# A change to a kernel

A Trainium2 kernel in raw Bass. Each change is traced through the code before it is run; then its result is given, and at the end why.

## The inputs

From the reference program:

~~~python
D_MODEL = 1024
BATCH = 1
SEQ = 256
DEPTH = 1
PLE_DIM = 256
EPS = 1e-6
ROPE_THETA = 10000.0
MOBA_HEADS = 8
MOBA_HEAD_DIM = 64
MOBA_BLOCK = 256
MOBA_TOPK = 3
MOBA_Q_CHUNK = 16
MOBA_WIDTH = MOBA_HEADS * MOBA_HEAD_DIM
MLA_HEADS = 8
MLA_Q_LORA = 256
MLA_KV_LORA = 128
MLA_NOPE_DIM = 64
MLA_ROPE_DIM = 32
MLA_V_DIM = 64
MLA_QK_DIM = MLA_NOPE_DIM + MLA_ROPE_DIM
MLA_WIDTH = MLA_HEADS * MLA_V_DIM
MLA_Q_BLOCK = 128
N_EXPERTS = 32
TOP_K = 4
D_EXPERT = 1024
SWIGLU_LIMIT = 7.0
SWIGLU_ALPHA = 1.702
EXPERT_ROW_BLOCK = 128
IN_SPLITS = (MOBA_WIDTH, MOBA_WIDTH, MOBA_WIDTH, MLA_Q_LORA, MLA_KV_LORA, MLA_ROPE_DIM, D_MODEL, D_MODEL)
D_IN = 3 * MOBA_WIDTH + MLA_Q_LORA + MLA_KV_LORA + MLA_ROPE_DIM + 2 * D_MODEL
CHUNK = 64
N_MEM = 256
MEM_HEADS = 4
MEM_HEAD_DIM = D_MODEL // MEM_HEADS
MIX_WIDTH = D_MODEL
HG_WIDTH = MIX_WIDTH // 2
HG_HEADS = 4
HG_HEAD_DIM = HG_WIDTH // HG_HEADS
SB_WIDTH = MIX_WIDTH - HG_WIDTH
SB_HEADS = 8
SB_BLOCK = 128
D_FF = 2816
def setup_inputs(seed=0):
    out = dict(first_inputs(seed))
    for name, value in second_inputs(seed + 1).items():
        if name != "x":
            out[name + "_2"] = value
    return out
def setup_inputs(seed=0):
    import zlib
    import numpy as np
    out = dict(_drawn_inputs(seed))
    spreads = {}
    factors = {'moba_q_norm': 3.197,
     'moba_k_norm': 4.007,
     'mla_q_lat_norm': 8.0,
     'mla_kv_lat_norm': 4.194,
     'mla_q_norm': 3.175,
     'mla_k_norm': 4.929,
     'b_gate_up': 8.0,
     'b_down': 8.0,
     'g_ple': 8.0,
     'ffn1_norm_2': 7.203,
     'mix_norm_2': 3.469,
     'hg_gnorm_2': 8.0,
     'sb_gnorm_2': 29.698,
     'mem_q_norm_2': 8.0,
     'mem_kv_norm_2': 8.0,
     'ffn2_norm_2': 22.838}
    for name, (base, spread) in spreads.items():
        noise = np.random.default_rng([zlib.crc32(name.encode()), seed]).standard_normal(out[name].shape)
        drawn = base * np.exp(spread * noise) if base else spread * noise
        out[name] = __import__('jax').numpy.asarray(drawn.astype(out[name].dtype))
    for name, factor in factors.items():
        out[name] = (out[name] * factor).astype(out[name].dtype)
    return out
~~~

## The kernel

This version passes the check below. Parts that the changes do not touch are left out, as marked.

~~~python
from contextlib import ExitStack
from typing import NamedTuple
import numpy as np
import concourse.bass as bass
from concourse import mybir
F32 = mybir.dt.float32
F32R = mybir.dt.float32r
BF16 = mybir.dt.bfloat16
I32 = mybir.dt.int32
ALU = mybir.AluOpType
ACT = mybir.ActivationFunctionType
AXX = mybir.AxisListType.X
S, D, EPS = 256, 1024, 1e-6
# ... lines 14 to 28 left out
    for half, cc, cs in ((32, C_RC, C_RS), (16, C_MC, C_MS)):
# ... lines 30 to 73 left out
        self.parts, self.of = [], {}
        add = self.add
# ... lines 76 to 108 left out
        for x, c0 in (("hv", 1024), ("hg", 1536)):
# ... lines 110 to 118 left out
    def add(self, key, parts, expert=-1, split=True):
        self.of[key] = [len(self.parts) + i for i in range(len(parts))]
# ... lines 121 to 130 left out
        self.slot, self.after, self.load_n = ({} for _ in range(3))
# ... lines 132 to 137 left out
class Count:
    def __init__(self, name, sem, known):
        self.name, self.sem, self.known, self.new = name, sem, known, {}
        self.last = None
    def stage(self, name):
        self.at, self.n = self.sem(f"{self.name}_{name}_done"), 0
    def now(self, *keys):
        self.n += 1
        for k in keys:
            assert k not in self.new, k
            self.new[k] = (self.at, self.n)
        self.last = self.at, self.n
        return self.at, 1
# ... lines 151 to 161 left out
def build(nc, d, out, known):
    plan = Plan()
    parts, of = plan.parts, plan.of
    with ExitStack() as ctx:
# ... lines 166 to 179 left out
        (x_t,) = place("xres", 2 * D, F32)
        xr_t, xr32 = place("xr", 4 * D, F32R, F32)
# ... lines 182 to 191 left out
        PS = ctx.enter_context(nc.psum_tensor("PS", [128, 8, 512], F32))
# ... lines 193 to 218 left out
        def rows(w, k0, nk, c0, n):
            return w[k0 * 128:(k0 + nk) * 128, c0:c0 + n].rearrange("(k p) n -> p k n", p=128)
        stat_at = [0]
        def stats(n):
            o = stat_at[0]
            stat_at[0] += n
            assert stat_at[0] <= 640
            return stat[:, o:o + n]
# ... lines 227 to 232 left out
        def hi(i):
            return held(ring_r, i, SLOT // 2)
        def lo(i):
            return held(ring_r, i, 0)
        def chunks(v, i):
            return v.rearrange("p (k n) -> p k n", k=parts[i].k)
        pe, act, dve, pool = (Count(n, sem, known.get(n)) for n in ("pe", "act", "dve", "pool"))
        def ready(i):
            if not parts[i].split:
                return loaded[plan.slot[i]], plan.load_n[i]
            return (dve if plan.on_vector(i) else pool)["lo", i]
        (x_in0, x_in1, id_in, colv_in, rowv_in, tables_in, hm_in, bgu_in, bd_in, wr_in, p_in, mem_in, final_in, out_done) = (
            sem(n + "_loaded") for n in ("x0", "x1", "ident", "colv", "rowv", "tables", "hm", "b_gu", "b_down",
                                         "w_router", "p", "mem", "final_norm", "out"))
# ... lines 247 to 249 left out
        tail = of["down", NE - 1][1]
# ... lines 251 to 257 left out
        xs = W(12096, 2, D)
        rx = stats(2)
# ... lines 260 to 275 left out
        s1 = PS[:, 0:4, :].rearrange("p b (j k) -> p (b j) k", j=2)
        s0 = PS[:, 4:6, :].rearrange("p b (j k) -> p (b j) k", j=4)
        yv = PS[:, 6:8, :].rearrange("p b (j q) -> p (b j) q", j=2)
        rc = bc(C(C_RC, 64).rearrange("p (h e) -> p h e", h=2), [128, 2, 16, 32], 2)
        rs = bc(C(C_RS, 64).rearrange("p (h e) -> p h e", h=2), [128, 2, 16, 32], 2)
        mc = bc(C(C_MC, 32).rearrange("p (h e) -> p h e", h=2), [128, 2, 8, 16], 2)
        ms = bc(C(C_MS, 32).rearrange("p (h e) -> p h e", h=2), [128, 2, 8, 16], 2)
        ss_a, ss_l, ss_b = stats(32), stats(4), stats(32)
        ss_q, ss_k = ss_b[:, 0:16], ss_b[:, 16:32]
# ... lines 285 to 292 stand in the diff
        PGr, PGr4 = R32(8192, 2, 256), R32(8192, 2, 4, 64)
        PGb = [B16(8704 + 512 * i, 2, 4, 128) for i in range(2)]
        PW = [R32(9728 + 256 * i, 256) for i in range(2)]
        gm, sg, uc = W(10240, 512), W(10752, 512), W(11264, 512)
        hh = gm
        HT = W(11776, 4, 128)
        YRh, YRl = R32(12288, 512), R32(12800, 512)
        BGU, R0, BD, WR = 20288, 15360, 16512, 17536
# ... lines 301 to 306 left out
        m8, nmx, sm_r = W(R0 + 400, 2, 8), stats(2), stats(2)
# ... lines 308 to 310 left out
        cs = stats(2)
# ... lines 312 to 322 left out
        normed = W(0, 2, D)
        KT, VM = 19968, 17920
        kT, vm = W(KT, 8, 256), W(VM, 2, 1024)
        mem, mem_sq, mT = W(14336, D), W(KT, D), xT
        pp = W(0, 2, 1024)
        hT = (R32(6144, 22, 256), R32(6144 + 5632, 22, 256))
# ... lines 329 to 350 left out
        lb, om, mxx, eb = stats(4), stats(4), stats(4), stats(4)
        ss_hg, ss_sb = stats(8), stats(16)
# ... lines 353 to 357 left out
        mixed = W(2048, 2, D)
        SBS = 64 ** -0.5
# ... lines 360 to 379 left out
        final_g = W(KT, 1024)
        m_mx, m_sm = [stats(2) for _ in range(4)], [stats(2) for _ in range(4)]
# ... lines 382 to 389 left out
        def tensor(e):
            def turn_pair(src, c0, m, bank, key):
                for c in range(m):
                    for h in range(2):
                        o = PS[:, bank, c * 256 + h * 128:c * 256 + h * 128 + 128]
                        t = e.transpose(o, src[:, h, (c0 + c) * 128:(c0 + c + 1) * 128], ident)
                t.then_inc(*pe.now(key))
            def tok(lT, of_w, h, o, key, chunk=None, nk=8):
                kper = nk // len(of_w)
                hs = slice(h * 128, (h + 1) * 128)
                for k in range(nk):
                    i, kk = of_w[k // kper], k % kper
                    if h == 0 and kk == 0:
                        e.wait_ge(*ready(i))
                    if chunk is not None and k % 2 == 0:
                        e.wait_ge(*dve[chunk, k // 2])
                    whi, wlo = chunks(hi(i), i), chunks(lo(i), i)
                    e.matmul(o, lT[0][:, k, hs], whi[:, kk, :], start=k == 0, stop=False, skip_group_check=True)
                    e.matmul(o, lT[0][:, k, hs], wlo[:, kk, :], start=False, stop=False, skip_group_check=True)
                    t = e.matmul(o, lT[1][:, k, hs], whi[:, kk, :], start=False, stop=k == nk - 1, skip_group_check=True)
                t.then_inc(*pe.now(key, *[("w", i) for i in of_w if h == 1]))
            def tok_part(lT, of_w, part, h, o, key, waits=()):
# ... lines 412 to 415 left out
                whi, wlo = chunks(hi(i), i), chunks(lo(i), i)
                for kk in range(nk):
                    k = part * nk + kk
                    if waits and kk % 2 == 0:
                        e.wait_ge(*waits[kk // 2])
                    if h == 0 and i == 0:
                        e.wait_ge(*dve["lo", 0, kk])
                    last = k == nk * len(of_w) - 1
                    e.matmul(o, lT[0][:, k, hs], whi[:, kk, :], start=k == 0, stop=False, skip_group_check=True)
                    e.matmul(o, lT[0][:, k, hs], wlo[:, kk, :], start=False, stop=False, skip_group_check=True)
                    t = e.matmul(o, lT[1][:, k, hs], whi[:, kk, :], start=False, stop=last, skip_group_check=True)
                t.then_inc(*pe.now(*([key] if last else [(key, part)]), *([("w", i)] if h else [])))
            def feat(rT, i, bank, key, chunk=None):
                e.wait_ge(*ready(i))
                whi, wlo = chunks(hi(i), i), chunks(lo(i), i)
                for j in range(2):
                    js, o = slice(j * 128, (j + 1) * 128), PS[:, bank, j * 256:(j + 1) * 256]
                    for k in range(8):
                        if chunk is not None and j == 0 and k % 2 == 0:
# ... lines 435 to 645 left out
            def logits(k):
                e.wait_ge(*(dve if k // 2 % 2 else act)["hT", k // 2, k % 2])
# ... lines 648 to 678 left out
            def gather(g, i, bank):
                e.wait_ge(*dve["PG", g])
                for c in range(2):
                    for h in range(2):
                        for z, half in enumerate((hnh, hnl)):
                            t = e.matmul(PS[:, bank, c * 256:(c + 1) * 256], half[:, h, 256 * i + c:256 * i + 256:2],
# ... lines 685 to 696 left out
            def gate_up(n):
# ... lines 698 to 703 left out
                for bank, c0 in ((BG, 0), (BU, DE)):
                    for hf in range(2):
                        e.matmul(PS[hf * 64:hf * 64 + 64, bank, :], one_e, bgub[0:96, c0 + hf * 512:c0 + hf * 512 + 512],
# ... lines 707 to 713 left out
                for kp in range(4):
                    if n == 0 and kp < 3:
                        gather(0, kp + 1, first_gathers[kp + 1])
                    w = of["gate_up", n][kp]
                    e.wait_ge(*ready(w))
                    if i == 0:
                        e.wait_ge(*dve["XG", g, kp])
                    for kk in range(2):
                        for bank, c0 in ((BG, 0), (BU, DE)):
                            for hf in range(2):
                                t = e.matmul(PS[hf * 64:hf * 64 + 64, bank, :],
                                             XG[g % 2][:, 2 * kp + kk, i * 64:(i + 1) * 64],
                                             chunks(raw(w), w)[:, kk, c0 + hf * 512:c0 + hf * 512 + 512], start=False,
                                             stop=kp == 3 and kk == 1, skip_group_check=True)
                    t.then_inc(*pe.now(("w", w), *([("gu", n)] if kp == 3 else [])))
            def beside(n):
# ... lines 730 to 732 left out
                if n in MEM_T:
                    j = MEM_T.index(n)
                    e.wait_ge(*dve["mem_n", j // 2])
                    for c in range(4):
                        k = 4 * (j % 2) + c
                        t = e.transpose(PS[:, BM, c * 128:(c + 1) * 128], mem[:, k * 128:(k + 1) * 128], ident)
# ... lines 739 to 750 left out
            def down(n):
                for kp in range(2):
                    if kp:
                        beside(n + 1)
                    w = of["down", n][kp]
                    if w != tail:
                        e.wait_ge(*ready(w))
                    for kk in range(4):
                        if w == tail:
                            e.wait_ge(*((tail_in[kk], 16) if kk < 3 else ready(w)))
                        for dh in range(2):
                            t = e.matmul(PS[dh * 64:dh * 64 + 64, BDN, :], HT[:, kk, kp * 64:kp * 64 + 64],
                                         chunks(raw(w), w)[:, kk, dh * 512:(dh + 1) * 512], start=kp == 0 and kk == 0,
                                         stop=kp == 1 and kk == 3, skip_group_check=True)
                    t.then_inc(*pe.now(("w", w), *([("dn", n)] if kp == 1 else [])))
            def combine(n):
                e.wait_ge(*dve["YR", n])
                for half in (YRh, YRl):
                    for h in range(2):
                        for dh in range(2):
                            p0 = dh * 64
                            t = e.matmul(PS[:, BY + 2 * h + dh, :], PW[n % 2][p0:p0 + 64, h * 128:(h + 1) * 128],
                                         half[p0:p0 + 64, :], start=False, stop=False, skip_group_check=True)
# ... lines 774 to 787 stand in the diff
                e.wait_ge(o_bias, 16)
                e.transpose(PS[:, 5, 0:16], obr, ident[0:16, 0:16]).then_inc(o_pe, 1)
                for j in range(8):
                    e.wait_ge(o_dma[j % 2], 32 * (j // 2 + 1))
                    e.wait_ge(o_v, 2 + 5 * j)
                    for i in range(2):
                        for k in range(8):
                            m = e.matmul(PS[:, 4, i * 256:(i + 1) * 256], ob[j % 2][:, i, k, :], hT32[:, k, :],
                                         start=k == 0, stop=k == 7)
                    m.then_inc(o_pe, 1)
                e.wait_ge(o_v, 2 + 5 * 8)
                for j in range(4):
                    e.wait_ge(o_dma[j % 2], 128 + 16 * (j // 2 + 1))
                    for kk in range(2):
                        for h in range(2):
                            for nb in range(2):
                                m = e.matmul(PS[:, 4 + 2 * h + nb, :], oh[:, 2 * j + kk, h * 128:(h + 1) * 128],
                                             ob2[j % 2][:, kk, nb * 512:(nb + 1) * 512],
                                             start=(j == 0 and kk == 0), stop=(j == 3 and kk == 1))
# ... lines 807 to 819 left out
            for n in range(NE):
# ... lines 821 to 830 left out
                if n == 1:
# ... lines 832 to 836 left out
                    for h in range(2):
                        for dh in range(2):
                            e.matmul(PS[:, BY + 2 * h + dh, :], cT[:, h * 128:(h + 1) * 128], bd[:, dh * 512:(dh + 1) * 512],
                                     start=True, stop=False, skip_group_check=True)
                if n:
                    e.wait_ge(*act["PW", n])
                    e.wait_ge(*dve["cs", n])
                    down(n - 1)
# ... lines 845 to 855 left out
                if n + 1 < NE:
                    if n:
                        e.wait_ge(*dve["YR", n - 1])
# ... lines 859 to 865 left out
            down(NE - 1)
            combine_last()
            pe.stage("ple")
# ... lines 869 to 876 left out
            for part in range(2):
                for h in range(2):
                    tok_part(xT, of["ple_gate", 0], part, h, PS[:, h, :], ("ple", 0, h),
                             [dve["pleT", 2 * part + i] for i in range(2)] if h == 0 else ())
            def ple_last(part, h):
                tok_part(xT, of["ple_gate", 1], part, h, PS[:, 2 + h, :], ("ple", 1, h))
            for part, h in ((0, 0), (0, 1), (1, 0)):
                ple_last(part, h)
            def ffn(f, xT):
                for blk in range(1, 11):
                    for x in ("gate", "up"):
                        if blk == 1 and x == "up":
                            e.wait_ge(*dve[f + "N", 3])
                        if blk == 2 and x == "up":
                            e.wait_ge(*act[f, "silu", 0])
                            e.wait_ge(*dve[f, "hT", 0])
                        if blk > 2:
                            e.wait_ge(*(act[f, "silu", blk - 2] if x == "gate" else dve[f, "hT", blk - 2]))
                        feat_halves(xT, of[f, x, blk][0], ffn_bank(x, blk), (f, x, blk),
                                    f + "N" if blk == 1 and x == "gate" else None)
                e.wait_ge(*dve[f, "hT", 9])
                e.wait_ge(*act[f, "silu", 10])
                for kp in range(9):
                    w = of[f, "down", kp][0]
                    e.wait_ge(*ready(w))
                    e.wait_ge(*dve[f, "hT", kp])
                    for kk, h in ((0, 0), (0, 1), (1, 0), (1, 1)):
                        c, hs = 2 * kp + kk, slice(h * 128, (h + 1) * 128)
                        for q, (z, half) in enumerate(((0, hi(w)), (0, lo(w)), (1, hi(w)))):
                            for nb in range(2):
                                t = e.matmul(PS[:, 4 + 2 * h + nb, :], hT[z][:, c, hs],
                                             chunks(half, w)[:, kk, nb * 512:(nb + 1) * 512], start=c == 0 and q == 0,
                                             stop=False, skip_group_check=True)
                    t.then_inc(*pe.now(("w", w)))
            def ffn_last(f, h, nb, end=False):
                hs = slice(h * 128, (h + 1) * 128)
                for kp in (9, 10):
                    w = of[f, "down", kp][0]
                    if h + nb == 0:
                        e.wait_ge(*ready(w))
                        e.wait_ge(*dve[f, "hT", kp])
                    for kk in range(2):
                        for z, half in ((0, hi(w)), (0, lo(w)), (1, hi(w))):
                            t = e.matmul(PS[:, 4 + 2 * h + nb, :], hT[z][:, 2 * kp + kk, hs],
                                         chunks(half, w)[:, kk, nb * 512:(nb + 1) * 512], start=False,
                                         stop=kp == 10 and kk == 1 and z == 1, skip_group_check=True)
# ... lines 923 to 928 stand in the diff
            pe.stage("ffn1")
            ffn("ffn1", xT)
            for nb, h in ((0, 0), (0, 1), (1, 0)):
                ffn_last("ffn1", h, nb)
            into("mix", 0, "mixT", mix_xT, [(of["qf", 2 + c][0], 4 + c, ("qf", 2 + c)) for c in range(2)],
                 lambda: ffn_last("ffn1", 1, 1, True), 7)
            pe.stage("mix")
            for c in range(2):
# ... lines 937 to 1037 left out
            def out_product(kh, nb, h):
# ... lines 1039 to 1042 left out
                for kk in range(4):
                    k = 4 * kh + kk
                    if nb == 0 and h == 0 and kk % 2 == 0:
                        e.wait_ge(*dve["mixedT", k // 2])
                    whi, wlo = chunks(hi(w), w), chunks(lo(w), w)
                    e.matmul(o, xT[0][:, k, hs], whi[:, kk, :], start=k == 4, stop=False, skip_group_check=True)
                    e.matmul(o, xT[0][:, k, hs], wlo[:, kk, :], start=False, stop=False, skip_group_check=True)
                    t = e.matmul(o, xT[1][:, k, hs], whi[:, kk, :], start=False, stop=k == 3, skip_group_check=True)
# ... lines 1051 to 1061 left out
            into("mem", 0, "mem_qT", oT, [(of["mem_q", c][0], 4 + c, ("mem_q", c)) for c in range(2)],
# ... lines 1063 to 1086 left out
            e.wait_ge(*act["RS", "mem"])
# ... lines 1088 to 1097 left out
            mem_values(1)
            mem_turn(3)
            mem_values(2)
            mem_values(3)
            def mem_out(b, h):
                tok(oT, of["mem_o", b], h, PS[:, 2 * b + h, :], ("mem_o", b, h), "oT" if b + h == 0 else None)
            for b, h in ((0, 0), (0, 1), (1, 0)):
                mem_out(b, h)
# ... lines 1106 to 1114 stand in the diff
                while made[0] <= i:
                    j = made[0]
                    made[0] += 1
                    if parts[j].split:
                        e.wait_ge(loaded[plan.slot[j]], plan.load_n[j])
                        e.copy(hi(j), raw(j)).then_inc(*act.now(("hi", j)))
            def turned(dst, i, bank, name, from_t, key):
                e.wait_ge(*pe[from_t])
                for c in range(2):
                    t = e.activation(dst[0][:, 2 * i + c, :], PS[:, bank, c * 256:(c + 1) * 256], ACT.Identity,
                                     scale=gain(name, 2 * i + c))
                    t.then_inc(*act.now((key, i, c)))
            def squares(name, h, nb, junk=None):
                e.wait_ge(*dve["x_" + name, h, nb])
                e.activation((normed if junk is None else junk)[:, h, nb * 512:(nb + 1) * 512], x[:, h, nb * 512:(nb + 1) * 512], ACT.Square,
                             accum_out=SUMS[name][:, 2 * h + nb:2 * h + nb + 1]).then_inc(*act.now(("sq_" + name, h, nb)))
            def root(name, h, ss):
                e.wait_ge(*dve["ms_" + name, h])
                e.activation(ss[:, h:h + 1], ss[:, h:h + 1], ACT.Sqrt).then_inc(*act.now(("root_" + name, h)))
            def exps(a, scale):
                e.wait_ge(*dve[a, "max1"])
                for o in range(8):
                    e.activation(P1[:, o, :], s1[:, o, :], ACT.Exp, bias=mx_s[a][:, o:o + 1], scale=scale if a == "moba" else rq[:, o:o + 1],
                                 accum_out=sm_s[a][:, o:o + 1]).then_inc(*act.now((a, "exp1", o)))
                e.wait_ge(*dve[a, "max0"])
                for o in range(8):
                    e.activation(P0[:, o, :], s0[:, o, :], ACT.Exp, bias=mx_s[a][:, 8 + o:9 + o], scale=scale if a == "moba" else rq[:, 8 + o:9 + o],
                                 accum_out=sm_s[a][:, 8 + o:9 + o]).then_inc(*act.now((a, "exp0", o)))
# ... lines 1143 to 1157 left out
            def squares_x(h, x_in):
                e.wait_ge(x_in, 16)
                e.activation(xs[:, h, :], x[:, h, :], ACT.Square,
                             accum_out=rx[:, h:h + 1]).then_inc(*act.now(("sq_xs", h)))
            def times_rx(o, ps, h, key):
                e.activation(o, ps, ACT.Identity, scale=rx[:, h:h + 1]).then_inc(*act.now(key))
# ... lines 1164 to 1169 left out
            for k in range(parts[0].k):
                e.copy(chunks(hi(0), 0)[:, k, :], chunks(raw(0), 0)[:, k, :]).then_inc(*act.now(("hi", 0, k)))
# ... lines 1172 to 1176 left out
            e.activation(rx, rx, ACT.Sqrt).then_inc(*act.now("root_x"))
# ... lines 1178 to 1184 left out
            e.activation(W(SC, 32, 64), qk3, ACT.Square).then_inc(*act.now("sq_a"))
            hi_to(7)
            e.wait_ge(*dve["ms_a"])
            e.activation(ss_a, ss_a, ACT.Sqrt).then_inc(*act.now("root_a"))
# ... lines 1189 to 1194 left out
            for i, (c0, c1) in enumerate(((0, 256), (256, 384))):
                for h in range(2):
                    e.activation(lat[:, h, c0:c1], cc[:, h, c0:c1], ACT.Square,
                                 accum_out=ss_l[:, 2 * i + h:2 * i + h + 1]).then_inc(*act.now(("sq_l", i, h)))
            for i in range(2):
                e.wait_ge(*dve["ms_l", i])
                e.activation(ss_l[:, 2 * i:2 * i + 2], ss_l[:, 2 * i:2 * i + 2], ACT.Sqrt).then_inc(*act.now(("root_l", i)))
# ... lines 1202 to 1206 left out
            for h in range(2):
                e.wait_ge(*pe["gate", 0, h])
                e.activation(gates[:, h, 0:512], PS[:, 6 + h, :], ACT.Sigmoid,
                             scale=rx[:, h:h + 1]).then_inc(*act.now(("gate", 0, h)))
# ... lines 1211 to 1221 left out
            e.activation(W(SC, 16, 96), qb, ACT.Square).then_inc(*act.now("sq_qb"))
            hi_to(15)
            e.wait_ge(*dve["k_pe"])
            e.activation(W(SC + 1536, 16, 96), kb, ACT.Square).then_inc(*act.now("sq_kb"))
# ... lines 1226 to 1230 left out
            e.activation(ss_b, ss_b, ACT.Sqrt).then_inc(*act.now("root_b"))
            for h in range(2):
                e.wait_ge(*pe["gate", 2, h])
                e.activation(gates[:, h, 1024:1536], PS[:, 6 + h, :], ACT.Sigmoid,
                             scale=rx[:, h:h + 1]).then_inc(*act.now(("gate", 2, h)))
# ... lines 1236 to 1266 left out
            e.activation(table_out, ident[:, 0:1], ACT.Sqrt).then_inc(*act.now("table0"))
# ... lines 1268 to 1274 left out
            def x_chunks(i):
                e.wait_ge(*pe["x_t", i])
                for c in range(2):
                    e.activation(hT32[:, 2 * i + c, :], PS[:, 4 + i, c * 256:c * 256 + 256], ACT.Identity,
                                 scale=gain("g_ffn", 2 * i + c)).then_inc(*act.now(("hT", i, c)))
# ... lines 1280 to 1284 left out
            e.activation(rn, rn, ACT.Sqrt).then_inc(*act.now("root_out"))
            x_chunks(2)
            e.wait_ge(*dve["factor_out"])
            for h in range(2):
                e.activation(hnh[:, h, :], x[:, h, :], ACT.Identity, scale=rn[:, h:h + 1]).then_inc(*act.now(("hnh", h)))
# ... lines 1290 to 1292 left out
            for h in range(2):
                e.activation(coef[:, h, :], lgx[:, h, 0:32], ACT.Exp, bias=nmx[:, h:h + 1]).then_inc(*act.now(("coef", h)))
# ... lines 1295 to 1299 left out
            def rows_out(n):
                e.wait_ge(*pe["dn", n])
                e.copy(YRh, PS[:, BDN, :]).then_inc(*act.now(("YR", n)))
            def spilled(n):
                e.wait_ge(o_go["act"], 1)
                e.sem_clear(o_go["act"])
                for j in range(8):
                    e.wait_ge(o_v, 2 + 5 * j + 1)
                    e.activation(osg, ogm, ACT.Sigmoid, scale=1.702).then_inc(o_a, 1)
# ... lines 1309 to 1316 left out
            def memory_norm(h):
                e.wait_ge(mem_in, 16 * (h + 1))
                e.activation(mem_sq, mem, ACT.Square, accum_out=ss_of["mem_s"][:, h:h + 1]).then_inc(*act.now(("sq_mem_s", h)))
# ... lines 1320 to 1342 left out
            for n in range(NE):
# ... lines 1344 to 1349 left out
                e.activation(sg, gm, ACT.Sigmoid, scale=1.702).then_inc(*act.now(("sg", n)))
# ... lines 1351 to 1375 left out
            e.activation(rp, rp, ACT.Sqrt).then_inc(*act.now("root_after"))
            hi_to(of["ple_gate", 1][1])
            e.wait_ge(*dve["factor_after"])
            def ple_gate(b, h):
                e.wait_ge(*pe["ple", b, h])
                e.activation(PS[:, 2 * b + h, :], PS[:, 2 * b + h, :], ACT.Sigmoid,
                             scale=rp[:, h:h + 1]).then_inc(*act.now(("ple", b, h)))
            def factor_root(name):
                e.wait_ge(*dve["ms_" + name])
                e.activation(ss_of[name], ss_of[name], ACT.Sqrt).then_inc(*act.now("root_" + name))
# ... lines 1386 to 1405 left out
            e.activation(table_out, ident[:, 0:1], ACT.Sqrt).then_inc(*act.now("table2"))
# ... lines 1407 to 1413 left out
            def ffn(f):
                for blk in range(11):
# ... lines 1416 to 1430 left out
                    e.copy(hT[0][:, 2 * blk:2 * blk + 2, :],
                           two(PS[:, 1, :]) if blk == 0 else ffn_halves("up", blk)[0]).then_inc(*act.now((f, "hT", blk)))
                if f == "ffn1":
# ... lines 1434 to 1436 left out
                    e.activation(notb[:, :], nge, ACT.Identity, scale=1e30).then_inc(*act.now("notb"))
                e.activation(table_out, ident[:, 0:1], ACT.Sqrt).then_inc(*act.now(f + "_table"))
# ... lines 1439 to 1462 left out
            def sq_copy(c, bank):
                e.wait_ge(*pe["sqk", c])
                e.activation(sq_[:, 2 * c:2 * c + 2, :], PS[:, bank, :].rearrange("p (c t) -> p c t", c=2), ACT.Identity,
                             scale=SBS).then_inc(*act.now(("sqk", c)))
# ... lines 1467 to 1475 left out
            def sb_exp(g):
# ... lines 1477 to 1482 left out
                e.activation(l, l, ACT.Exp, scale=-1.0).then_inc(*act.now(("sb_exp", g)))
            def sb_ln(g):
                l, m, z = sb_views(g)
                e.wait_ge(*act["sb_exp", g])
                e.activation(l, l, ACT.Ln, bias=1.0).then_inc(*act.now(("sb_ln", g)))
# ... lines 1488 to 1554 left out
            e.activation(W(EEO, 16, 64), so16, ACT.Square).then_inc(*act.now("sq_sb"))
            table(ACT.Sqrt, "table_sqrt")
            hi_to(of["out2", 0][0])
            e.wait_ge(*dve["ms_sb"])
            e.activation(ss_sb, ss_sb, ACT.Sqrt).then_inc(*act.now("root_sb"))
            table(ACT.Silu, "table_silu2")
            tok_copy("hg", 1)
            table(ACT.Sqrt, "table_sqrt2")
# ... lines 1563 to 1565 left out
            e.activation(W(EO, 8, 128), PS[:, 0:2, :].rearrange("p h (g d) -> p (h g) d", g=4),
                         ACT.Square).then_inc(*act.now("sq_hg"))
            e.wait_ge(*dve["ms_hg"])
            e.activation(ss_hg, ss_hg, ACT.Sqrt).then_inc(*act.now("root_hg"))
# ... lines 1570 to 1573 left out
            for h in range(2):
                squares("mem", h, 0)
            for i in range(2):
                turned(oT, i, i, "mem_q_norm_2", ("mem_qT", i), "mem_qT")
            for h in range(2):
                squares("mem", h, 1)
            factor_root("mem")
# ... lines 1581 to 1583 left out
            factor_row("mem", 6)
            act.stage("memory")
            def mem_exps(hd):
                e.wait_ge(*dve["mem_max", hd])
                for h in range(2):
                    e.activation(m_P[:, 2 * hd + h, :], m_s[:, 2 * hd + h, :], ACT.Exp, bias=m_mx[hd][:, h:h + 1], scale=m_scale,
                                 accum_out=m_sm[hd][:, h:h + 1]).then_inc(*act.now(("mem_exp", hd, h)))
# ... lines 1591 to 1610 left out
            table(ACT.Sqrt, "table4")
            hi_to(of["mem_o", 1][1] + 1)
            for h in range(2):
                squares("ffn2", h, 0)
# ... lines 1615 to 1617 left out
            for h in range(2):
                squares("ffn2", h, 1)
            factor_root("ffn2")
            for i in (2, 3):
                turned(xT, i, 4 + i, "ffn2_norm_2", ("ffn2T", i), "ffn2T")
            hi_to(of["mem_o", 1][1] + 4)
            factor_row("ffn2", 2)
            renormed("ffn2", 4, xT2)
# ... lines 1626 to 1634 stand in the diff
                while made[0] <= i:
                    j = made[0]
                    made[0] += 1
                    if parts[j].split and plan.on_vector(j):
                        e.wait_ge(*act["hi", j])
                        e.tensor_tensor(lo(j), raw(j), hi(j).bitcast(F32), ALU.subtract).then_inc(*dve.now(("lo", j)))
            def turned(dst, i, bank, name, key):
                e.wait_ge(*act[key, i, 1])
# ... lines 1643 to 1651 left out
            def mean_square(ss, n, key):
                e.tensor_scalar(ss, ss, 1.0 / n, EPS, ALU.mult, ALU.add).then_inc(*dve.now(key))
            def inverse(ss, root):
                e.wait_ge(*act[root])
                e.reciprocal(ss, ss).then_inc(*dve.now(("inv", root)))
                e.wait_ge(*dve.last)
            def normalize(name, h, ss, src, dst, key, sums=None):
                if sums is None:
                    e.wait_ge(*act["sq_" + name, h])
                else:
                    e.wait_ge(*act["sq_" + sums, h, 1])
                    e.tensor_tensor(ss[:, h:h + 1], SUMS[sums][:, 2 * h:2 * h + 1], SUMS[sums][:, 2 * h + 1:2 * h + 2],
                                    ALU.add).then_inc(*dve.now(("sum_" + name, h)))
                    e.wait_ge(*dve.last)
                mean_square(ss[:, h:h + 1], D, ("ms_" + name, h))
                inverse(ss[:, h:h + 1], ("root_" + name, h))
                e.tensor_scalar(dst[:, h, :], src[:, h, :], ss[:, h:h + 1], None, ALU.mult).then_inc(*dve.now((key, h)))
            def head_squares(ss, v, g, dd, o, key):
# ... lines 1670 to 1672 left out
                e.tensor_reduce(ss, sq, AXX, ALU.add).then_inc(*dve.now((key, "sum")))
# ... lines 1674 to 1683 left out
            def masked_max(a, scale):
# ... lines 1685 to 1687 left out
                for n, part, of_part, c0 in (("1", s1[:, :, 128:256], s1, 0), ("0", s0, s0, 8)):
                    e.tensor_tensor(part, part, cm, ALU.add).then_inc(*dve.now((a, "mask" + n)))
                    e.wait_ge(*dve.last)
                    e.tensor_reduce(mx[:, c0:c0 + 8], of_part, AXX, ALU.max).then_inc(*dve.now((a, "top" + n)))
                    e.wait_ge(*dve.last)
                    m = mx[:, c0:c0 + 8]
                    if a == "moba":
                        t = e.tensor_scalar(m, m, -scale, None, ALU.mult)
                    else:
                        t = e.scalar_tensor_tensor(out=m, in0=m, scalar=-1.0, in1=rq[:, c0:c0 + 8], op0=ALU.mult, op1=ALU.mult)
                    t.then_inc(*dve.now((a, "max" + n)))
            def token_factor(rn, sums, key):
                e.tensor_tensor(rn, sums[:, 0:4:2], sums[:, 1:4:2], ALU.add).then_inc(*dve.now("sum_" + key))
                e.wait_ge(*dve.last)
                mean_square(rn, D, "ms_" + key)
                e.wait_ge(*act["root_" + key])
                e.reciprocal(rn, rn).then_inc(*dve.now("factor_" + key))
            def probs(a, n):
                c0, p = (0, P1) if n else (8, P0)
                sm = sm_s[a][:, c0:c0 + 8]
                e.wait_ge(*act[a, f"exp{n}", 7])
                e.reciprocal(sm, sm).then_inc(*dve.now((a, "inv", n)))
# ... lines 1710 to 1721 left out
            for k in range(parts[0].k):
                e.wait_ge(*act["hi", 0, k])
                e.tensor_tensor(chunks(lo(0), 0)[:, k, :], chunks(raw(0), 0)[:, k, :], chunks(hi(0), 0)[:, k, :].bitcast(F32),
                                ALU.subtract).then_inc(*dve.now(("lo", 0, k)))
# ... lines 1726 to 1730 left out
            mean_square(rx, D, "ms_x")
            e.wait_ge(*act["root_x"])
            e.reciprocal(rx, rx).then_inc(*dve.now("rx"))
# ... lines 1734 to 1737 left out
            mean_square(ss_a, 64, "ms_a")
            lo_to(7)
            inverse(ss_a, "root_a")
# ... lines 1741 to 1748 left out
            for i, (n, last) in enumerate(((256, 1), (128, 1))):
                e.wait_ge(*act["sq_l", i, 1])
                mean_square(ss_l[:, 2 * i:2 * i + 2], n, ("ms_l", i))
            lo_to(8)
            for i in range(2):
                inverse(ss_l[:, 2 * i:2 * i + 2], ("root_l", i))
            for h in range(2):
                for i, (c0, c1) in enumerate(((0, 256), (256, 384))):
                    t = e.tensor_scalar(lat[:, h, c0:c1], cc[:, h, c0:c1], ss_l[:, 2 * i + h:2 * i + h + 1], None, ALU.mult)
# ... lines 1758 to 1864 left out
            for p0, key in ((0, "bias_1"), (64, "bias_2")):
                e.wait_ge(*act["bias_1", 64] if p0 else act["bias_hi"])
                e.tensor_tensor(bgu[p0:96, :], bgu[p0:96, :], bgub[p0:96, :], ALU.subtract).then_inc(*dve.now((key, "rest")))
# ... lines 1868 to 1871 left out
            def x_chunks(i):
                e.wait_ge(*pe["x_t", i])
                for c in range(2):
                    e.tensor_scalar(hT32[:, 2 * i + c, :], PS[:, 4 + i, c * 256:c * 256 + 256], gain("g_ffn", 2 * i + c), None,
                                    ALU.mult).then_inc(*dve.now(("hT", i, c)))
# ... lines 1877 to 1884 left out
            def normed_rest(h, c0, c1, key):
                e.wait_ge(*act["hnh", h])
                e.scalar_tensor_tensor(out=hnl[:, h, c0:c1], in0=x[:, h, c0:c1], scalar=rn[:, h:h + 1],
                                       in1=hnh[:, h, c0:c1].bitcast(F32), op0=ALU.mult, op1=ALU.subtract).then_inc(*dve.now(key))
# ... lines 1889 to 1924 left out
            def rows_rest(n):
                e.wait_ge(*act["YR", n])
                e.tensor_tensor(YRl, PS[:, BDN, :], YRh.bitcast(F32), ALU.subtract).then_inc(*dve.now(("YR", n)))
# ... lines 1928 to 1960 left out
            def memory_norm(h):
                ss = ss_of["mem_s"][:, h:h + 1]
# ... lines 1963 to 1965 left out
                e.tensor_scalar(mem, mem, ss, None, ALU.mult).then_inc(*dve.now(("mem_n", h)))
# ... lines 1967 to 1988 left out
            e.reciprocal(sm_r, sm_r).then_inc(*dve.now("coef_i"))
# ... lines 1990 to 2048 left out
            def ple_out(b, h):
                o, r, q = x[:, h, b * 512:(b + 1) * 512], pp[:, h, b * 512:(b + 1) * 512], PS[:, 2 * b + h, :]
                e.wait_ge(*act["ple", b, h])
# ... lines 2052 to 2089 left out
            def lower_bound():
# ... lines 2091 to 2097 left out
                e.reciprocal(eb, eb).then_inc(*dve.now("lb_inv"))
# ... lines 2099 to 2102 left out
            def ffn(f):
                for blk in range(11):
# ... lines 2105 to 2123 left out
                    e.wait_ge(*act[f, "hT", blk])
                    e.wait_ge(*dve.last)
                    hv, lv = (z[:, 2 * blk:2 * blk + 2, :] for z in hT)
                    e.tensor_tensor(lv, u, hv.bitcast(F32), ALU.subtract).then_inc(*dve.now((f, "hT", blk)))
# ... lines 2128 to 2132 left out
            def ffn_out(f, after, h, nb):
                residual(after, h, nb, 4 + 2 * h + nb, (f, "down", h, nb), 0.5)
# ... lines 2135 to 2249 left out
            def out_norm(what, v, ss, s2, dst, dd, key):
                e.wait_ge(*act["sq_" + what])
                e.tensor_reduce(ss, s2, AXX, ALU.add).then_inc(*dve.now("sum_" + what))
                e.wait_ge(*dve.last)
                mean_square(ss, dd, "ms_" + what)
                inverse(ss, "root_" + what)
                e.tensor_tensor(dst, v, bc(ss, [128, 1024 // dd, dd], 2), ALU.mult).then_inc(*dve.now(key))
# ... lines 2257 to 2269 left out
            for nb, h in ((0, 0), (0, 1), (1, 0)):
                residual("mem", h, nb, 4 + 2 * nb + h, ("out2", nb, h))
            for i in range(2):
                turned(oT, i, i, "mem_q_norm_2", "mem_qT")
            residual("mem", 1, 1, 7, ("out2", 1, 1))
            factor("mem")
# ... lines 2276 to 2288 left out
            def mem_probs(hd):
                P = m_P[:, 2 * hd:2 * hd + 2, :]
                e.wait_ge(*act["mem_exp", hd, 1])
                e.reciprocal(m_sm[hd], m_sm[hd]).then_inc(*dve.now(("mem_inv", hd)))
# ... lines 2293 to 2298 left out
            e.wait_ge(*act["RS", "mem"])
# ... lines 2300 to 2317 left out
            for h in range(2):
                residual("ffn2", h, 0, h, ("mem_o", 0, h))
            lo_to(of["mem_o", 1][1] + 1)
            residual("ffn2", 0, 1, 2, ("mem_o", 1, 0))
            for i in range(2):
                turned(xT, i, 4 + i, "ffn2_norm_2", "ffn2T")
            residual("ffn2", 1, 1, 3, ("mem_o", 1, 1))
            lo_to(of["mem_o", 1][1] + 2)
            factor("ffn2")
            for i in (2, 3):
                turned(xT, i, 4 + i, "ffn2_norm_2", "ffn2T")
            lo_to(of["mem_o", 1][1] + 3)
            renormed("ffn2", 4, "ffn2_norm_2", xT2, "ffn2N")
            dve.stage("ffn2")
# ... lines 2332 to 2347 stand in the diff
            def lo_to(i):
                while made[0] <= i:
                    j = made[0]
                    made[0] += 1
                    if parts[j].split and not plan.on_vector(j):
                        e.wait_ge(*act["hi", j])
                        e.tensor_tensor(lo(j), raw(j), hi(j).bitcast(F32), ALU.subtract).then_inc(*pool.now(("lo", j)))
            pool.stage("split")
# ... lines 2356 to 2370 left out
            e.dma_start(mem, d["mem_2"][0:128, :]).then_inc(mem_in, 16)
            for g in range(NE // 4):
# ... lines 2373 to 2382 left out
                if g == 2:
                    e.wait_ge(*pe["beside", MEM_T[1]])
                    e.dma_start(mem, d["mem_2"][128:256, :]).then_inc(mem_in, 16)
            lo_to(of["ple_gate", 0][0])
            e.wait_ge(*pe["mem_scores", 3])
            e.dma_start(final_g, d["final_norm_2"].to_broadcast([128, D])).then_inc(final_in, 16)
        def sync(e):
# ... lines 2390 to 2392 left out
            def load_to(i):
                while made[0] <= i:
# ... lines 2395 to 2397 left out
                    if plan.after[j] is not None:
                        e.wait_ge(*pe["w", plan.after[j]])
                    if p.name in PACKED:
                        src = w[p.c0 // p.n].rearrange("p (k n) -> p k n", k=p.k)
                    elif p.expert < 0:
                        src = rows(w, p.k0, p.k, p.c0, p.n)
                    else:
                        src = w[p.expert][p.k0 * 128:(p.k0 + p.k) * 128, :].rearrange("(p k) n -> p k n", p=128)
                    if j == tail:
                        for k in range(3):
                            e.dma_start(chunks(raw(j), j)[:, k, :], src[:, k, :]).then_inc(tail_in[k], 16)
                        e.dma_start(chunks(raw(j), j)[:, 3, :], src[:, 3, :]).then_inc(loaded[plan.slot[j]], 16)
                    else:
                        e.dma_start(chunks(raw(j), j), src).then_inc(loaded[plan.slot[j]], 16)
            load_to(of["down", CHECK - 2][1] + NS)
# ... lines 2413 to 2429 left out
            e.wait_ge(*dve["counts"])
            most = e.value_load(cnt[0:1, 32:33], min_val=0, max_val=S)
            with e.If(most > CAP):
                e.wait_ge(*pe["comb", CHECK - 2])
                with e.Fori(0, NE) as n:
                    m = e.value_load(cnt[0:1, bass.ds(n, 1)], min_val=0, max_val=S)
                    with e.If(m > CAP):
                        spilled(n)
# ... lines 2438 to 2445 stand in the diff
            block.vector(vector)
            block.scalar(scalar)
            block.gpsimd(gpsimd)
        return {c.name: c.table() for c in (pe, act, dve, pool)}
def kernel(**inputs):
    import concourse.bacc as bacc
    from concourse.bass_utils import run_bass_kernel_spmd
    a = {k: np.asarray(v) for k, v in inputs.items()}
# ... lines 2454 to 2466 left out
    arrays["final_norm_2"] = np.ascontiguousarray(a["final_norm_2"].reshape(1, D))
    arrays["colv"] = np.ascontiguousarray(np.concatenate([a[n].reshape(-1, 128).T for n, _ in COLV], axis=1))
    arrays["rowv"] = np.ascontiguousarray(np.concatenate([a[n].reshape(1, -1) for n, _ in ROWV], axis=1))
    known = {}
    for _ in range(2):
# ... lines 2472 to 2474 left out
        out = nc.dram_tensor("out_0", (S, D), F32, kind="ExternalOutput").ap()
        known = build(nc, d, out, known)
    r = run_bass_kernel_spmd(nc, [{f"in_{n}": v for n, v in arrays.items()}], core_ids=[0])
    return r.results[0]["out_0"].reshape(1, S, D)
~~~

## The check

Each version is built for the chip and then run in the instruction-level simulator with its race detector on. The run must end, and the outputs must be finite and agree with the reference within bounds. A version can fail by a data race, a semaphore race, a deadlock, NaN or inf, wrong values, a read of memory that it has not written, or a refusal by the build. The simulator fills memory that was never written with NaN and refuses most reads of bytes that still belong to an earlier tile.

## Change 1, to the kernel above

~~~diff
--- before.py
+++ after.py
@@ -285,8 +285,12 @@
         mx_s, sm_s = {n: stats(16) for n in ("moba", "mla")}, {n: stats(16) for n in ("moba", "mla")}
         rq = stats(16)
         table_out, tables_out = stats(1), stats(12)
-        SUMS = {n: stats(4) for n in ("out", "after", "ple", "mix", "mem", "ffn2", "final")}
+        SUMS = {n: stats(4) for n in ("out", "after", "ple", "mix", "mem", "ffn2")}
         ss_of = {n: stats(2) for n in ("out", "after", "mem_s", "ple", "mix", "mem", "ffn2", "final")}
+        final_root = stats(2)
+        fs = stats(5)
+        FINAL = [[(512 * i, 512, fs[:, i:i + 1]) for i in range(2)],
+                 [(0, 512, fs[:, 2:3]), (512, 256, fs[:, 3:4]), (768, 256, fs[:, 4:5])]]
         hT32 = W(18240, 8, 256)
         hnl, hnh, rn = R32(0, 2, D), R32(2048, 2, D), ss_of["out"]
         XG = [W(4096, 8, 256), W(6144, 8, 256)]
@@ -774,14 +778,15 @@
                 t.then_inc(*pe.now(("comb", n)))
             def combine_last():
                 n = NE - 1
-                e.wait_ge(*dve["YR", n])
-                for dh in range(2):
-                    for h in range(2):
-                        p0 = dh * 64
-                        for half in (YRh, YRl):
+                for half in (YRh, YRl):
+                    e.wait_ge(*(act if half is YRh else dve)["YR", n])
+                    for dh in range(2):
+                        for h in range(2):
+                            p0 = dh * 64
                             t = e.matmul(PS[:, BY + 2 * h + dh, :], PW[n % 2][p0:p0 + 64, h * 128:(h + 1) * 128],
                                          half[p0:p0 + 64, :], start=False, stop=half is YRl, skip_group_check=True)
-                        t.then_inc(*pe.now(("y", h, dh)))
+                            if half is YRl:
+                                t.then_inc(*pe.now(("y", h, dh)))
             def spilled(n):
                 e.wait_ge(o_go["pe"], 1)
                 e.sem_clear(o_go["pe"])
@@ -923,6 +928,16 @@
                     if end and kp == 9:
                         t.then_inc(*pe.now(("w", w)))
                 t.then_inc(*pe.now((f, "down", h, nb), *([("w", w)] if end else [])))
+            def ffn_end(f):
+                for c in range(2):
+                    for kp in (9, 10):
+                        w = of[f, "down", kp][0]
+                        for kk in range(2):
+                            for z, half in ((0, hi(w)), (0, lo(w)), (1, hi(w))):
+                                t = e.matmul(PS[:, 7, c * 256:(c + 1) * 256], hT[z][:, 2 * kp + kk, 128:256],
+                                             chunks(half, w)[:, kk, 512 + c * 256:768 + c * 256], start=False,
+                                             stop=kp == 10 and kk == 1 and z == 1, skip_group_check=True)
+                    t.then_inc(*pe.now((f, "end", c)))
             def ffn_two(f):
                 return [(of[f, x, 0][0], i, (f, x, 0)) for i, x in enumerate(("gate", "up"))]
             into("ple", 4, "ffn1T", xT2, ffn_two("ffn1"), lambda: ple_last(1, 1), 2)
@@ -1106,9 +1121,9 @@
             into("ffn2", 4, "ffn2T", xT, ffn_two("ffn2"), lambda: mem_out(1, 1), 2)
             pe.stage("ffn2")
             ffn("ffn2", xT2)
-            for h in range(2):
-                for nb in range(2):
-                    ffn_last("ffn2", h, nb)
+            for h, nb in ((0, 0), (0, 1), (1, 0)):
+                ffn_last("ffn2", h, nb)
+            ffn_end("ffn2")
         def scalar(e):
             made = [0]
             def hi_to(i):
@@ -1626,9 +1641,19 @@
             act.stage("ffn2")
             ffn("ffn2")
             for h in range(2):
-                for nb in range(2):
-                    squares("final", h, nb)
-                root("final", h, ss_of["final"])
+                for c0, n, sums in FINAL[h]:
+                    e.wait_ge(*dve["x_final", h, c0])
+                    e.activation(normed[:, h, c0:c0 + n], x[:, h, c0:c0 + n], ACT.Square, accum_out=sums).then_inc(*act.now(("sq_final", h, c0)))
+                e.wait_ge(*act.last)
+                e.wait_ge(*dve["part_final", h])
+                e.activation(final_root[:, h:h + 1], FINAL[h][-1][2], ACT.Sqrt, bias=ss_of["final"][:, h:h + 1],
+                             scale=1.0 / D).then_inc(*act.now(("root_final", h)))
+                e.wait_ge(*dve["inv_final", h])
+                e.wait_ge(*dve["gained", h])
+                e.activation(normed[:, h, 0:512], normed[:, h, 0:512], ACT.Identity,
+                             scale=ss_of["final"][:, h:h + 1]).then_inc(*act.now(("result", h)))
+                e.wait_ge(*act["result", h])
+                e.dma_start(out[h * 128:(h + 1) * 128, 0:512], normed[:, h, 0:512]).then_inc(out_done, 16)
         def vector(e):
             made = [0]
             def lo_to(i):
@@ -2332,16 +2357,28 @@
             ffn("ffn2")
             e.wait_ge(final_in, 16)
             for h in range(2):
-                for nb in range(2):
-                    ffn_out("ffn2", "final", h, nb)
-                ss = ss_of["final"][:, h:h + 1]
-                e.wait_ge(*act["sq_final", h, 1])
-                e.tensor_tensor(ss, SUMS["final"][:, 2 * h:2 * h + 1], SUMS["final"][:, 2 * h + 1:2 * h + 2],
-                                ALU.add).then_inc(*dve.now(("sum_final", h)))
+                ss, pieces = ss_of["final"][:, h:h + 1], FINAL[h]
+                for c0, n, _ in pieces:
+                    if c0 == pieces[-1][0]:
+                        for c1, _, sums in pieces[:-1]:
+                            e.wait_ge(*act["sq_final", h, c1])
+                        if h:
+                            e.tensor_tensor(ss, pieces[0][2], pieces[1][2], ALU.add).then_inc(*dve.now("sum_final"))
+                            e.wait_ge(*dve.last)
+                        e.tensor_scalar(ss, ss if h else pieces[0][2], 1.0 / D, EPS, ALU.mult,
+                                        ALU.add).then_inc(*dve.now(("part_final", h)))
+                    e.wait_ge(*pe[("ffn2", "down", h, c0 // 512) if n == 512 else ("ffn2", "end", c0 // 256 - 2)])
+                    o = x[:, h, c0:c0 + n]
+                    e.scalar_tensor_tensor(out=o, in0=PS[:, 4 + 2 * h + c0 // 512, c0 % 512:c0 % 512 + n], scalar=0.5, in1=o,
+                                           op0=ALU.mult, op1=ALU.add).then_inc(*dve.now(("x_final", h, c0)))
+                    if c0 == 0:
+                        e.wait_ge(*act["sq_final", h, 0])
+                        e.tensor_tensor(normed[:, h, 0:512], x[:, h, 0:512], final_g[:, 0:512],
+                                        ALU.mult).then_inc(*dve.now(("gained", h)))
+                e.wait_ge(*act["root_final", h])
+                e.reciprocal(ss, final_root[:, h:h + 1]).then_inc(*dve.now(("inv_final", h)))
                 e.wait_ge(*dve.last)
-                mean_square(ss, D, ("ms_final", h))
-                inverse(ss, ("root_final", h))
-                e.scalar_tensor_tensor(out=normed[:, h, :], in0=x[:, h, :], scalar=ss, in1=final_g, op0=ALU.mult,
+                e.scalar_tensor_tensor(out=normed[:, h, 512:D], in0=x[:, h, 512:D], scalar=ss, in1=final_g[:, 512:D], op0=ALU.mult,
                                        op1=ALU.mult).then_inc(*dve.now(("result", h)))
         def gpsimd(e):
             made = [0]
@@ -2438,8 +2475,8 @@
             load_to(len(parts) - 1)
             for h in range(2):
                 e.wait_ge(*dve["result", h])
-                e.dma_start(out[h * 128:(h + 1) * 128, :], normed[:, h, :]).then_inc(out_done, 16)
-            e.wait_ge(out_done, 32)
+                e.dma_start(out[h * 128:(h + 1) * 128, 512:D], normed[:, h, 512:D]).then_inc(out_done, 16)
+            e.wait_ge(out_done, 64)
         with nc.Block() as block:
             block.sync(sync)
             block.tensor(tensor)
~~~

### Trace

1. The hunks, in order.
- Stats: `SUMS["final"]` goes; `final_root` (2 columns) and `fs` (5) come; `FINAL[0]` has pieces at columns 0 and 512, `FINAL[1]` at 0, 512 (256 wide) and 768 (256 wide).
- `combine_last`: the `half` loop moves outside; a new wait on `act["YR", n]`; banks `BY..BY+3`.
- `ffn_end`: new matmuls into bank 7, columns 0:256 then 256:512, keys `(f, "end", c)`.
- Tensor tail: `ffn_last("ffn2", 1, 1)` is replaced by `ffn_end("ffn2")`.
- Scalar tail: squares per piece into `normed`, Sqrt into `final_root`, scaling of `normed[:, h, 0:512]`, a DMA to `out`.
- Vector tail: residual per piece from banks 4 to 7, keys `part_final`, `gained`, `inv_final`, `result`.
- Sync tail: stores columns 512:1024, waits `out_done` 64.

2. Stats space. The count changes by −4 + 2 + 5 = +3 against the limit of 640. The `stats` calls add up to 272 columns with the change, so the total fits. Each `fs` column is first written by an `accum_out` and read after a wait on its `sq_final` key or `act.last`.

3. `combine_last`. Is `YRh` ready when only `act["YR", n]` is waited? `rows_out` writes it: `e.copy(YRh, PS[:, BDN, :]).then_inc(*act.now(("YR", n)))`. `YRl` is read after `dve["YR", n]`, which `rows_rest` raises. Both reads are covered. The keys `("y", h, dh)` come in the same order as before: (0,0), (1,0), (0,1), (1,1).

4. Do the early `YRh` matmuls collide in PSUM with `rows_rest`? That reads bank `BDN`, while the matmuls write `BY+2h+dh`, four banks that accumulate from `n == 1` onward while `down` restarts `BDN` with `start=True` for every expert. They must therefore be different banks. The row tiles `p0 = 0` and `p0 = 64` go to banks differing in `dh`; one bank always sees the same row tile. Closed by the index `BY + 2 * h + dh`.

5. `ffn_end` waits. The removed `ffn_last("ffn2", 1, 1)` had none: its waits stand under `if h + nb == 0`, which the first call still runs for kp 9 and 10. It ran with `end=False`, so no `("w", w)` key is lost. Only the key `("ffn2", "down", 1, 1)` goes; the vector tail asks for `"down"` at (0,0), (0,1), (1,0) alone, since those are the pieces with `n == 512`.

6. `ffn_end` values. Bank 7 is `4 + 2*1 + 1`, tokens 128:256, output columns 512:1024. For c = 0 the weights are columns 512:768 into bank columns 0:256; for c = 1, 768:1024 into 256:512. This matches the old slice `nb * 512:(nb + 1) * 512` cut in two. `ffn` wrote all 512 columns of bank 7 from `start=c == 0 and q == 0`, so the written-bits are set and `start=False` adds. The Trainium skill, page "PSUM — Partial Sum Buffer", states that setting the last-matmul flag has no observable effect on hardware, so there the `stop` at c = 0 does not disturb c = 1; the matmuls of `ffn_end` also all carry `skip_group_check=True`.

7. Vector trip h = 0. Piece 0: wait `("ffn2", "down", 0, 0)`, read bank 4. Piece 512 is last: wait `sq_final` (0,0), form `ss = fs[0]/D + EPS`, wait `("ffn2", "down", 0, 1)`, read bank 5. After the key for bank 4 the tensor engine writes only banks 5, 6, 7, and after the key for bank 5 only 6 and 7. No shared bank. One PSUM input per instruction is legal.

8. Vector trip h = 1. Piece 0 reads bank 6 after `("ffn2", "down", 1, 0)`; the tensor engine is then on bank 7. Piece 512 has `n = 256`: it waits `("ffn2", "end", 512 // 256 - 2)`, that is c = 0, and reads `PS[:, 7, 0:256]` on all 128 partitions.

9. What is the tensor engine doing then? After `t.then_inc(*pe.now((f, "end", 0)))` the loop goes straight to c = 1: 2 × 2 × 3 = 12 matmuls into `PS[:, 7, 256:512]`, all 128 partitions. `ffn_end` contains no `wait_ge`. The vector read of columns 0:256 waits only for the c = 0 increment, not for `("ffn2", "end", 1)`.

10. Does another wait order them indirectly? Before that read the vector engine has waited on `act["sq_final", 1, 0]`, `act["root_final", 0]` and its own keys. Those scalar instructions depend on `dve["x_final", ...]`, `part_final`, `inv_final` and `gained`, which trace back to tensor keys no later than `("ffn2", "down", 1, 0)`. The first wait on `("ffn2", "end", 1)` belongs to piece 768, one instruction later. So a VectorE read and TensorE writes of bank 7 are unordered. The Trainium skill, page "PSUM — Partial Sum Buffer", states that two engines in one bank and quadrant collide even at disjoint columns, and that guarding must be by bank, not by address. This is a PSUM bank conflict; the missing order holds on every schedule.

11. The `normed` writes. Scalar's Square writes `normed[:, h, 0:512]` as junk; vector overwrites it with `gained` after `e.wait_ge(*act["sq_final", h, 0])`, which also follows `x_final`, so the read of `x` is covered. Scalar rescales it after `dve["gained", h]` and `dve["inv_final", h]`. Vector's last write to 512:1024 follows `root_final`, which follows `e.wait_ge(*act.last)`, the last square. The DMA on the scalar queue waits `act["result", h]`.

12. The `ss` column. Vector writes it (`part_final`), scalar reads it as bias after that key, vector overwrites it with the reciprocal after `root_final`, and both readers wait for `inv_final` or `dve.last`. The value is sqrt(last/D + others/D + EPS), the full root mean square; for h = 1 the others are `fs[2] + fs[3]` and the last is `fs[4]`. The output is x · g · (1/root) in both halves.

13. Deadlock? Vector at h = 1 needs `sq_final` (1,0); scalar reaches it after `result` 0, which needs `inv_final` 0 and `gained` 0, both issued earlier by vector. At piece 768 vector needs `sq_final` (1,512), which needs `x_final` (1,512), already issued. No cycle forms.

14. `out_done`. Two stores from scalar and two from sync, 16 each, total 64; the only wait is the full 64, which needs all four complete. The destinations are disjoint column halves of `out`.

15. Weighing. Values, keys and semaphore counts are consistent, and steps 3 to 7 close on their lines. The stats total fits, and its growth is three columns. The one open fault is step 10: the read of `PS[:, 7, 0:256]` beside the c = 1 matmuls into the same bank. The bytes differ, so the values may come out right, but nothing orders the two engines on bank 7. The forecast is a failure by a PSUM bank conflict.

Verdict before the run: it fails with a data race (chance of passing: 17 in 100).

### Result

The version failed with a data race.

~~~text
PsumBankConflict: PSUM bank conflict (core 0): DVE READ(PS) and the earlier PE WRITE(PS) both use PSUM bank 7, partitions 0-31, and nothing orders them: the earlier instruction is PE instruction #7041 and engine DVE is only synchronized with PE instructions through #7029.
Prior Instruction I-9138 :  PE Matmult out=[dt.float32@PS_set+3840:[[4096, 128], [1, 256]]] in=[dt.float32r@ring1_50_set+20224:[[20480, 128], [1, 256]], dt.float32r@work1_52_set+17280:[[22400, 128], [1, 128]]] start_tensor_calc=False stop_tensor_calc=True tile_size=(128, 128) tile_position=(0, 0)  update:S[pe_ffn2_done]++1
Current Instruction I-10951 : DVE TensorScalarPtr wait:S[pe_ffn2_done]>=33 out=[dt.float32@xres0_54_set+1536:[[2048, 128], [1, 256]]] in=[dt.float32@PS_set+3584:[[4096, 128], [1, 256]], 0.5, dt.float32@xres0_54_set+1536:[[2048, 128], [1, 256]]] op0=AluOpType.mult reverse0=False op1=AluOpType.add reverse1=False apply_transpose=False is_tensor_scalar_addr=False is_scalar_tensor_tensor=True is_tensor_tensor_scan=False negate_second_output=False  update:S[dve_ffn2_done]++1
~~~

## Trying a fix

Step 10 found it: the DVE read of `PS[:, 7, 0:256]` waits for `pe_ffn2_done` >= 33, key `("ffn2", "end", 0)`, PE #7029. PE #7041 is the last of the 12 c = 1 matmuls into bank 7. Both bank 7 pieces must wait for `("ffn2", "end", 1)`.

~~~diff
--- before.py
+++ after.py
@@ -2368,5 +2368,5 @@
                         e.tensor_scalar(ss, ss if h else pieces[0][2], 1.0 / D, EPS, ALU.mult,
                                         ALU.add).then_inc(*dve.now(("part_final", h)))
-                    e.wait_ge(*pe[("ffn2", "down", h, c0 // 512) if n == 512 else ("ffn2", "end", c0 // 256 - 2)])
+                    e.wait_ge(*pe[("ffn2", "down", h, c0 // 512) if n == 512 else ("ffn2", "end", 1)])
                     o = x[:, h, c0:c0 + n]
                     e.scalar_tensor_tensor(out=o, in0=PS[:, 4 + 2 * h + c0 // 512, c0 % 512:c0 % 512 + n], scalar=0.5, in1=o,
~~~

Key `("ffn2", "end", 1)` is raised by the tensor engine's last matmul, so no write to bank 7 can stand beside either 256-column read. Banks 4, 5 and 6 keep their keys and are left before they are read. `ffn_end` waits for nothing, so no cycle arises, and no count or stats column changes. The remaining risk is a fault behind the first one: the early `YRh` matmuls, judged small. Chance of passing: 91 in 100.

The patched version passed the check.

The run confirms that the wait on `("ffn2", "end", 1)` removes the conflict; the patched version was not run on a chip. The patch cures the fault: no matmul into bank 7 follows that key. It gives up the overlap of the column-512 read with the c = 1 matmuls, and nothing printed waits on `("ffn2", "end", 0)` any more. Accumulating the two halves in separate banks would be another place to mend.

## Why change 1 failed

The rule is in the Trainium skill, page "PSUM — Partial Sum Buffer": two engines in one bank and quadrant collide even at disjoint columns, so the guard goes by bank. Before the change, `ffn_last("ffn2", 1, 1)` raised one key after all its matmuls, and `ffn_out` read under it.

A chip could be harmed too: by that page, overlapping accesses raise `PSUM_COLLISION` and the reader mostly gets wrong data.

The trace in hindsight. Step 10 decided it, on the counts of steps 8 and 9. Its phrase "one instruction later" is a miscount: after the read of piece 512, vector issues the `sum_final` add and the `part_final` scaling, with their waits, before it waits on `("ffn2", "end", 1)`; the conclusion does not depend on it. One inference of step 15 does not hold for a chip: "The bytes differ, so the values may come out right". By the PSUM page, a read that overlaps a write in the same bank and quadrant mostly gets wrong data, whichever columns the two touch. Step 2's count holds: the patched version keeps the three extra columns and was built and passed, so they fit within 640. Step 4 inferred that `BDN` and `BY` differ, their definitions being left out; the patched version keeps `combine_last` as changed, and the check raised nothing there. No second fault showed.

To carry over. When a matmul output is split into column pieces of one PSUM bank so that another engine can start early, check that every matmul into that bank and quadrant, not only those that write the columns being read, is ordered against each read: either the read waits for the matmul, or the matmul waits for the read.
